# A change to a kernel

A Trainium2 kernel in raw Bass. Each change is traced through the code before it is run; then its result is given, and at the end why.

## The inputs

From the reference program:

~~~python
D_MODEL = 1024
BATCH = 1
SEQ = 512
DEPTH = 2
HEAD_DIM = 64
NSA_HEADS = 8
NSA_KV_GROUPS = 2
NSA_HPG = NSA_HEADS // NSA_KV_GROUPS
NSA_WIDTH = NSA_HEADS * HEAD_DIM
KV_WIDTH = NSA_KV_GROUPS * HEAD_DIM
CMP_BLOCK = 32
CMP_STRIDE = 16
CMP_HIDDEN = 128
SEL_BLOCK = 64
SEL_TOPK = 16
WINDOW = 512
Q_BLOCK = 128
GM_GROUPS = 8
GM_CHUNK = 128
GM_WIDTH = GM_GROUPS * HEAD_DIM
N_BRANCH = 2
D_FF = 2816
ROPE_THETA = 10000.0
EPS = 1e-6
NEG = -1e30
FORCE = 1e4
IN_SIZES = [NSA_WIDTH, 6 * KV_WIDTH, 3 * NSA_HEADS, 2 * GM_WIDTH, D_MODEL, D_MODEL]
IN_WIDTH = sum(IN_SIZES)
IN_SPLITS = np.cumsum(IN_SIZES)[:-1].tolist()
GRID_W = 64
CTX_LEN = 256
N_MIXERS = 2
N_POOL_GROUPS = 4
POOL_WINDOWS = (2, 4, 8, 16)
POOL_GROUP_DIM = D_MODEL // N_POOL_GROUPS
HEAD_DIM_2 = 128
N_Q_HEADS = D_MODEL // HEAD_DIM_2
N_KV_HEADS = 2
Q_PER_KV = N_Q_HEADS // N_KV_HEADS
QKV_DIM = (N_Q_HEADS + 2 * N_KV_HEADS) * HEAD_DIM_2
D_FF_2 = 4 * D_MODEL
N_MOD = 6
N_POOL_LAYERS = (DEPTH + 1) // 2
def setup_inputs(seed=0):
    out = dict(first_inputs(seed))
    for name, value in second_inputs(seed + 1).items():
        if name != "x":
            out[name + "_2"] = value
    return out
def setup_inputs(seed=0):
    import zlib
    import numpy as np
    out = dict(_drawn_inputs(seed))
    spreads = {}
    factors = {'cmp_pe': 7.724,
     'gm_ln_g': 4.613,
     'gm_ln_b': 4.607,
     'gm_bs': 3.21,
     'b_ada_2': 2.676,
     'g_mix_pre_2': 3.464,
     'g_mix_post_2': 2.702,
     'g_mlp_post_2': 2.881,
     'g_q_2': 8.0,
     'g_k_2': 8.0}
    for name, (base, spread) in spreads.items():
        noise = np.random.default_rng([zlib.crc32(name.encode()), seed]).standard_normal(out[name].shape)
        drawn = base * np.exp(spread * noise) if base else spread * noise
        out[name] = __import__('jax').numpy.asarray(drawn.astype(out[name].dtype))
    for name, factor in factors.items():
        out[name] = (out[name] * factor).astype(out[name].dtype)
    return out
~~~

## The kernel

This version passes the check below. Parts that the changes do not touch are left out, as marked.

~~~python
from contextlib import ExitStack
import numpy as np
import concourse.bass as bass
from concourse import mybir
F32 = mybir.dt.float32
F32R = mybir.dt.float32r
BF16 = mybir.dt.bfloat16
ALU = mybir.AluOpType
ACT = mybir.ActivationFunctionType
AX = mybir.AxisListType.X
D = 1024
KT = 8
S = 512
C = 256
NF = 22
NF2 = 32
EPS = 1e-6
ENGINES = ("pe", "act", "dve", "pool", "sp")
def ffn_chunks(nf):
    out, at = [], 0
    while at < nf:
        out.append((at, min(4, nf - at)))
        at += 4
    return out
def plan():
    out = []
    def cols(a, idx, r0, nk, c0, n, w):
        for c in range(c0, c0 + n, w):
            out.append((a, idx, r0, nk, c, min(w, c0 + n - c)))
    def ffn1(l, j):
        cs = ffn_chunks(NF)
        for i, (f0, nf) in enumerate(cs):
            for p in range(0, nf, 2):
                out.append(("ffn_w_in", (l, j), 0, KT, (f0 + p) * 128, 256))
                out.append(("ffn_w_in", (l, j), 0, KT, (NF + f0 + p) * 128, 256))
            for g0, ng in ([cs[i - 1]] if i else []) + ([(f0, nf)] if i == len(cs) - 1 else []):
                cols("ffn_w_out", (l, j), g0 * 128, ng, 0, D, 2048 // ng)
    def ffn2(l):
        cs = ffn_chunks(NF2)
        for i, (f0, nf) in enumerate(cs):
            cols("w_mlp_in_2", (l,), 0, KT, f0 * 128, nf * 128, 256)
            for g0, ng in ([cs[i - 1]] if i else []) + ([(f0, nf)] if i == len(cs) - 1 else []):
                cols("w_mlp_out_2", (l,), g0 * 128, ng, 0, D, 2048 // ng)
    for l in range(2):
# ... lines 45 to 67 left out
def ada_plan():
    out = [(1, l, m, True, False) for l in range(2) for m in range(9)]
    out += [(2, 0, m, True, True) for m in range(6)]
    out += [(2, 1, m, True, m < 2) for m in range(6)]
    return out
VEC = {}
def vec_layout():
    at, out = 0, {}
    for name, n in (("norm_g", 48), ("ada_b", 144), ("final_g", 8), ("b_ada_2", 96), ("g_mix_pre_2", 16),
                    ("g_mix_post_2", 16), ("g_mlp_pre_2", 16), ("g_mlp_post_2", 16), ("pool_scale_2", 8),
                    ("g_q_2", 1), ("g_k_2", 1), ("c", 8), ("c_2", 8), ("c_ctx_2", 8)):
        out[name] = at
        at += n
    return out, at
class Program:
    def __init__(self, nc, ctx):
        self.nc, self.ctx = nc, ctx
        self.queue = {e: [] for e in ENGINES}
        self.count = {e: 0 for e in ENGINES}
        self.sem = {e: ctx.enter_context(nc.semaphore("s_" + e)) for e in ENGINES}
        self.seen = {e: {} for e in ENGINES}
        self.dma_sems = {}
        self.n = 0
    def wait(self, e, *tokens):
        for t in tokens:
            if t is None:
                continue
            if isinstance(t, list):
                self.wait(e, *t)
                continue
            key, sem, val = t
            if self.seen[e].get(key, 0) < val:
                self.seen[e][key] = val
                self.queue[e].append(lambda g, sem=sem, val=val: g.wait_ge(sem, val))
    def op(self, e, fn, *tokens):
        self.wait(e, *tokens)
        self.count[e] += 1
        self.queue[e].append(lambda g, fn=fn, s=self.sem[e]: fn(g).then_inc(s, 1))
        return (e, self.sem[e], self.count[e])
    def quiet(self, e, fn, *tokens):
        self.wait(e, *tokens)
        self.queue[e].append(fn)
    def last(self, e):
        return (e, self.sem[e], self.count[e]) if self.count[e] else None
    def dma(self, e, name, out, in_, *tokens):
        self.wait(e, *tokens)
        if name not in self.dma_sems:
            self.dma_sems[name] = [self.ctx.enter_context(self.nc.semaphore("d_" + name)), 0]
        d = self.dma_sems[name]
        d[1] += 16
        self.queue[e].append(lambda g, s=d[0]: g.dma_start(out, in_).then_inc(s, 16))
        return ("d_" + name, d[0], d[1])
    def everyone(self):
        return [self.last(e) for e in ("pe", "act", "dve", "pool")]
    def barrier(self):
        now = self.everyone()
        for e in ENGINES:
            self.wait(e, now)
    def emit(self, block):
        def run(e):
            def body(g):
                for f in self.queue[e]:
                    f(g)
            return body
        block.tensor(run("pe"))
        block.scalar(run("act"))
        block.vector(run("dve"))
        block.gpsimd(run("pool"))
        block.sync(run("sp"))
def build(nc, A, out):
    ctx = ExitStack()
    P = Program(nc, ctx)
    slots = plan()
    adas = ada_plan()
    VEC, NV = vec_layout()
    names = [0]
    def sb(scope, name, shape, dt=F32):
        names[0] += 1
        return scope.enter_context(nc.sbuf_tensor(f"{name}_{names[0]}", shape, dt))
    with ctx:
        h = sb(ctx, "h", [128, KT, S])
        nH = sb(ctx, "nH", [128, KT, S], F32R)
        nL = sb(ctx, "nL", [128, KT, S], F32R)
        NR, NW, NA = 2, 4, 2
        raw = [sb(ctx, f"raw{i}", [128, 2048]) for i in range(NR)]
        WH = [sb(ctx, f"WH{i}", [128, 2048], F32R) for i in range(NW)]
        WL = [sb(ctx, f"WL{i}", [128, 2048], F32R) for i in range(NW)]
        araw = [sb(ctx, f"araw{i}", [128, 1024]) for i in range(NA)]
        aacc = [sb(ctx, f"aacc{i}", [128, 1024]) for i in range(2)]
        vec = sb(ctx, "vec", [128, NV])
        cs = sb(ctx, "cs", [128, 24])
        mods = sb(ctx, "mods", [128, 38 * 8])
        der = sb(ctx, "der", [128, 2, 32])
        ident = sb(ctx, "ident", [128, 128])
        ones = sb(ctx, "ones", [128, 128])
        epsc = sb(ctx, "epsc", [128, 1])
        tiny = sb(ctx, "tiny", [128, 64])
        banks = [ctx.enter_context(nc.psum_tensor(f"ps{i}", [128, 512], F32)) for i in range(8)]
        class Banks(dict):
            def __init__(self):
                super().__init__({b: None for b in range(8)})
                self.order = list(range(6))
            def __setitem__(self, b, token):
                super().__setitem__(b, token)
                if b < 6:
                    if b in self.order:
                        self.order.remove(b)
                    self.order.append(b)
        bank_free = Banks()
        def take():
            b = bank_free.order.pop(0)
            return b, bank_free[b]
        def mm(out_, lhsT, rhs, start, stop, *tokens, inc=False, **kw):
            f = lambda g: g.matmul(out_, lhsT, rhs, start=start, stop=stop, **kw)
            if inc:
                return P.op("pe", f, *tokens)
            P.quiet("pe", f, *tokens)
        def tr(out_, in_, idn, *tokens, inc=False):
            f = lambda g: g.transpose(out_, in_, idn)
            if inc:
                return P.op("pe", f, *tokens)
            P.quiet("pe", f, *tokens)
        def act(out_, in_, func, *tokens, **kw):
            return P.op("act", lambda g: g.activation(out_, in_, func, **kw), *tokens)
        def tt(out_, a, b, op, *tokens, e="dve"):
            return P.op(e, lambda g: g.tensor_tensor(out_, a, b, op), *tokens)
        def ts(out_, a, s1, s2, op0, op1, *tokens, e="dve"):
            if s2 is None:
                return P.op(e, lambda g: g.tensor_scalar(out_, a, s1, None, op0), *tokens)
            return P.op(e, lambda g: g.tensor_scalar(out_, a, s1, s2, op0, op1), *tokens)
        def stt(out_, a, s, b, op0, op1, *tokens):
            return P.op("dve", lambda g: g.scalar_tensor_tensor(out=out_, in0=a, scalar=s, in1=b, op0=op0, op1=op1),
                        *tokens)
        def cp(e, out_, in_, *tokens):
            if e == "act":
                return act(out_, in_, ACT.Copy, *tokens)
            return P.op(e, lambda g: g.tensor_copy(out_, in_), *tokens)
        t_vec = P.dma("sp", "vec", vec[:, :], A["vec"])
        t_id = P.dma("sp", "ident", ident[:, :], A["ident"])
        t_h = P.dma("sp", "h", h[:, :, :], A["xT"])
        t_ones = P.op("dve", lambda g: g.memset(ones[:, :], 1.0))
        t_eps = P.op("dve", lambda g: g.memset(epsc[:, :], EPS))
        t_cs = act(cs[:, :], vec[:, VEC["c"]:VEC["c"] + 24], ACT.Silu, t_vec)
        for e in ("pe", "act", "dve", "pool"):
            P.wait(e, t_vec, t_id, t_ones, t_eps, t_cs)
        def V(name, i=0, n=8):
            return vec[:, VEC[name] + i:VEC[name] + i + n]
        offs, at = [], 0
        for s in slots:
            offs.append(at)
            at += 128 * s[3] * s[5]
        W = A["wst"]
        st = dict(loaded=0, split=0, used=0)
        t_raw = [None] * len(slots)
        t_hi = [None] * len(slots)
        t_lo = [None] * len(slots)
        t_use = [None] * len(slots)
        def load(k):
            n = slots[k][3] * slots[k][5]
            src = W[offs[k]:offs[k] + 128 * n].rearrange("(p n) -> p n", p=128)
            free = [t_hi[k - NR], t_lo[k - NR]] if k >= NR else None
            t_raw[k] = P.dma("sp", f"raw{k % NR}", raw[k % NR][:, 0:n], src, free)
        def split(k):
            n = slots[k][3] * slots[k][5]
            free = t_use[k - NW] if k >= NW else None
            r, a, b = raw[k % NR], WH[k % NW], WL[k % NW]
            t_hi[k] = act(a[:, 0:n], r[:, 0:n], ACT.Copy, t_raw[k], free)
            t_lo[k] = tt(b[:, 0:n], r[:, 0:n], a[:, 0:n].bitcast(F32), ALU.subtract, t_raw[k], free, t_hi[k])
        def advance():
            done_ = next((i for i in range(st["used"] + 1) if i == st["used"] or t_use[i] is None))
            while st["split"] < min(done_ + NW, len(slots)):
                while st["loaded"] < min(st["split"] + NR, len(slots)):
                    if st["loaded"] >= NR and t_lo[st["loaded"] - NR] is None:
                        break
                    load(st["loaded"])
                    st["loaded"] += 1
                split(st["split"])
                st["split"] += 1
            while st["loaded"] < min(st["split"] + NR, len(slots)):
                load(st["loaded"])
                st["loaded"] += 1
        def slot(want):
            k = st["used"]
            assert slots[k][0] == want, (slots[k], want)
            advance()
            st["used"] += 1
            ada_step()
            _, _, _, nk, _, nc_ = slots[k]
            hi = WH[k % NW][:, 0:nk * nc_].rearrange("p (k c) -> p k c", k=nk)
            lo = WL[k % NW][:, 0:nk * nc_].rearrange("p (k c) -> p k c", k=nk)
            return k, hi, lo, [t_hi[k], t_lo[k]]
        def done(k, tok):
            t_use[k] = tok
        mod_col, c_ = {}, 0
        for b_, l_, m_, a1, a2 in adas:
            mod_col[(b_, l_, m_, 0)] = c_
            c_ += 8
            if a2:
                mod_col[(b_, l_, m_, 1)] = c_
                c_ += 8
        assert c_ <= 38 * 8
        ad = dict(step=0, loaded=0, pend=[])
        t_araw, t_aread, t_acc = {}, {}, [None, None]
        t_red = [None, None]
        acc_i = [0]
        t_mod = {}
        cur = {}
        def ada_load(j):
            t_araw[j] = P.dma("sp", f"araw{j % NA}", araw[j % NA][:, :], A["ast"][j], t_aread.get(j - NA))
        def ada_flush():
            for b, psb, t_pe, m, bias in ad["pend"]:
                t = tt(mods[:, m:m + 8], banks[b][:, 0:8], bias, ALU.add, t_pe)
                bank_free[b] = t
                t_mod[m] = t
            ad["pend"] = []
        def ada_step():
            j = ad["step"]
            if j >= 8 * len(adas):
                ada_flush()
                return
            while ad["loaded"] < min(8 * len(adas), j + NA):
                ada_load(ad["loaded"])
                ad["loaded"] += 1
            b_, l_, m_, a1, a2 = adas[j // 8]
            kt = j % 8
            if kt == 1:
                ada_flush()
            w = araw[j % NA]
            kinds = [0, 1] if a2 else [0]
            for q in kinds:
                if kt == 0:
                    cur[q] = acc_i[0]
                    acc_i[0] = (acc_i[0] + 1) % 2
                a = cur[q]
                col = (0 if b_ == 1 else 8 + 8 * q) + kt
                if kt == 0:
                    t = ts(aacc[a][:, :], w[:, :], cs[:, col:col + 1], None, ALU.mult, None, t_araw[j], t_red[a])
                else:
                    t = stt(aacc[a][:, :], w[:, :], cs[:, col:col + 1], aacc[a][:, :], ALU.mult, ALU.add,
                            t_araw[j], t_acc[a])
                t_acc[a] = t
            t_aread[j] = t
            ad["step"] += 1
            if kt == 7:
                for q in kinds:
                    a = cur[q]
                    b, free = take()
                    for f in range(8):
                        t_pe = mm(banks[b][:, f:f + 1], aacc[a][:, f * 128:f * 128 + 128], ones[:, 0:1], True, True,
                                  free, t_acc[a], inc=(f == 7))
                    t_red[a] = t_pe
                    bias = V("ada_b", l_ * 72 + m_ * 8) if b_ == 1 else V("b_ada_2", l_ * 48 + m_ * 8)
                    ad["pend"].append((b, None, t_pe, mod_col[(b_, l_, m_, q)], bias))
        def mod(b_, l_, m_, q=0):
            m = mod_col[(b_, l_, m_, q)]
            while m not in t_mod:
                if any(p[3] == m for p in ad["pend"]):
                    ada_flush()
                else:
                    ada_step()
            return mods[:, m:m + 8], t_mod[m]
        der_i = [0]
        der_read = [None, None]
        def scaled_gain(g, b_, l_, m_, q=0):
            sh, t1 = mod(b_, l_, m_, q)
            sc, t2 = mod(b_, l_, m_ + 1, q)
            i = der_i[0]
            der_i[0] = 1 - i
            G = der[:, i, 0:8]
            t = stt(G, sc, 1.0, g, ALU.add, ALU.mult, t1, t2, P.last("act"), P.last("dve"), P.last("pool"))
            return G, sh, [t, t1]
        def rstd(scope, tiles, toks, N, dim, pre="n"):
            sq = [sb(scope, f"sq{i}", [128, N]) for i in range(2)]
            ssum = sb(scope, "ssum", [128, N])
            dg = sb(scope, "dg", [128, N])
            t_add = [None] * len(tiles)
            for i, (x, tk) in enumerate(zip(tiles, toks)):
                o = ssum if len(tiles) == 1 else sq[i % 2]
                t = act(o[:, :], x, ACT.Square, tk, t_add[i - 2] if i >= 2 else None)
                if i == 0:
                    t_first = t
                    t_add[0] = t
                elif i == 1:
                    t_add[0] = t_add[1] = tt(ssum[:, :], sq[0][:, :], sq[1][:, :], ALU.add, t_first, t)
                else:
                    t_add[i] = tt(ssum[:, :], ssum[:, :], sq[i % 2][:, :], ALU.add, t, t_add[i - 1])
            t_sum = t_add[-1]
            nt = N // 128
            b, free = take()
            for j in range(nt):
                t = mm(banks[b][:, j:j + 1], ssum[:, j * 128:j * 128 + 128], ones[:, 0:1], True, True,
                       free, t_sum, inc=(j == nt - 1))
            s = sb(scope, "rs", [128, 8])
            t = act(s[:, 0:nt], banks[b][:, 0:nt], ACT.Sqrt, t, bias=epsc[:, 0:1], scale=1.0 / dim)
            bank_free[b] = t
            t = P.op("dve", lambda g: g.reciprocal(s[:, 4:4 + nt], s[:, 0:nt]), t)
            for j in range(nt):
                td = ts(dg[:, j * 128:j * 128 + 128], ident[:, :], s[:, 4 + j:5 + j], None, ALU.mult, None, t)
            b, free = take()
            t = mm(banks[b][:, 0:N], ones[:, :], dg[:, :], True, True, free, td, inc=True)
            return b, t
        def halves(dH, dL, y, tok, free=None):
            t1 = act(dH, y, ACT.Copy, tok, free)
            t2 = tt(dL, y, dH.bitcast(F32), ALU.subtract, tok, t1, free)
            return [t1, t2]
        def normed(tiles, toks, N, G, Sh, t_gs, keep=None):
            outs = []
            with ExitStack() as sc:
                P.barrier()
                b, t_r = rstd(sc, tiles, toks, N, D)
                t_ = [sb(sc, f"t{i}", [128, N]) for i in range(2)]
                y_ = [sb(sc, f"y{i}", [128, N]) for i in range(2)]
                ty = [None] * len(tiles)
                tl = [None] * len(tiles)
                th = [None] * len(tiles)
                for i, x in enumerate(tiles):
                    t, y = t_[i % 2], y_[i % 2]
                    fr = [ty[i - 2], th[i - 2]] if i >= 2 else None
                    t1 = tt(t[:, :], x, banks[b][:, 0:N], ALU.mult, t_r, toks[i], fr)
                    if i == len(tiles) - 1:
                        bank_free[b] = t1
                    sh = Sh[:, i:i + 1] if Sh is not None else None
                    if keep is not None:
                        if sh is None:
                            ty[i] = th[i] = ts(keep(i), t[:, :], G[:, i:i + 1], None, ALU.mult, None, t1, t_gs)
                        else:
                            ty[i] = th[i] = act(keep(i), t[:, :], ACT.Identity, t1, t_gs, scale=G[:, i:i + 1], bias=sh)
                        outs.append(ty[i])
                        continue
                    th[i] = act(nH[:, i, 0:N], t[:, :], ACT.Identity, t1, t_gs, scale=G[:, i:i + 1], bias=sh)
                    ty[i] = ts(y[:, :], t[:, :], G[:, i:i + 1], sh, ALU.mult, ALU.add, t1, t_gs,
                               tl[i - 2] if i >= 2 else None, e="pool")
                    tl[i] = tt(nL[:, i, 0:N], y[:, :], nH[:, i, 0:N].bitcast(F32), ALU.subtract, ty[i], th[i])
                    outs.append([th[i], tl[i]])
            return outs
        def groups(k, hi, lo, tw, xH, xL, tx, N, each=None):
            nk = hi.shape[1]
            res = []
            for c in range(hi.shape[2] // 128):
                b, free = take()
                cc = slice(c * 128, c * 128 + 128)
                for i in range(nk):
                    for n, (w, x) in enumerate(((hi, xH), (hi, xL), (lo, xH))):
                        t = mm(banks[b][:, 0:N], w[:, i, cc], x(i), i == 0 and n == 0, i == nk - 1 and n == 2,
                               free, tw, tx[i], inc=(i == nk - 1 and n == 2))
                res.append((b, t))
                if c == hi.shape[2] // 128 - 1:
                    done(k, t)
                if each:
                    each(c, b, t)
            return res
        def wide(sl, xH, xL, tx, N):
            cols, res = [], []
            for (k, hi, lo, tw) in sl:
                for c in range(hi.shape[2] // 128):
                    b, free = take()
                    cols.append((b, free, k, hi, lo, tw, slice(c * 128, c * 128 + 128)))
            nk = sl[0][1].shape[1]
            toks = {}
            for i in range(nk):
                for b, free, k, hi, lo, tw, cc in cols:
                    for n, (w, x) in enumerate(((hi, xH), (hi, xL), (lo, xH))):
                        t = mm(banks[b][:, 0:N], w[:, i, cc], x(i), i == 0 and n == 0, i == nk - 1 and n == 2,
                               free, tw, tx[i], inc=(i == nk - 1 and n == 2), skip_group_check=True)
                    toks[b] = t
            for b, free, k, *_ in cols:
                res.append((b, toks[b]))
                done(k, toks[b])
            return res
        nHk = lambda N: (lambda i: nH[:, i, 0:N])
        nLk = lambda N: (lambda i: nL[:, i, 0:N])
        def ffn(nf, w_in, w_out, tx, N, gated, sink):
            with ExitStack() as sc:
                P.barrier()
                hH = sb(sc, "hH", [128, 2, 4, N], F32R)
                hL = sb(sc, "hL", [128, 2, 4, N], F32R)
                a_ = [sb(sc, f"a{i}", [128, N]) for i in range(2)]
                y_ = [sb(sc, f"hy{i}", [128, N]) for i in range(2)]
                chunks = ffn_chunks(nf)
                t_hid = {}
                t_out = {}
                rd = [None, None]
                ra = [None, None]
                n_ = [0]
                def hidden(ci):
                    f0, cn = chunks[ci]
                    free_h = t_out.get(ci - 2)
                    for p in range(0, cn, 2):
                        ta, us = {}, {}
                        def first(i, b, t):
                            u = us[i] = n_[0] % 2
                            n_[0] += 1
                            ta[i] = act(a_[u][:, :], banks[b][:, 0:N], ACT.Silu if gated else ACT.Relu, t, ra[u])
                            bank_free[b] = ta[i]
                            if not gated:
                                finish(i, tt(y_[u][:, :], a_[u][:, :], a_[u][:, :], ALU.mult, ta[i], rd[u]))
                        def second(i, b, t):
                            u = us[i]
                            ty = tt(y_[u][:, :], a_[u][:, :], banks[b][:, 0:N], ALU.mult, ta[i], t, rd[u])
                            bank_free[b] = ty
                            finish(i, ty)
                        def finish(i, ty):
                            u = us[i]
                            ra[u] = ty
                            rd[u] = halves(hH[:, ci % 2, p + i, :], hL[:, ci % 2, p + i, :], y_[u][:, :], ty, free_h)
                            t_hid[(ci, p + i)] = rd[u]
                        if ci == 0 and p == 0:
                            res = wide([slot(w_in) for _ in range(2 if gated else 1)], nHk(N), nLk(N), tx, N)
                            for i in range(2):
                                first(i, *res[i])
                            for i in range(2 if gated else 0):
                                second(i, *res[2 + i])
                        else:
                            groups(*slot(w_in), nHk(N), nLk(N), tx, N, first)
                            if gated:
                                groups(*slot(w_in), nHk(N), nLk(N), tx, N, second)
                def outp(ci):
                    f0, cn = chunks[ci]
                    tx_ = [t_hid[(ci, f)] for f in range(cn)]
                    o = 0
                    while o < 8:
                        q = slot(w_out)
                        def each(c, b, t):
                            bank_free[b] = sink(ci == 0, o + c, b, t)
                        res = groups(*q, lambda i: hH[:, ci % 2, i, :], lambda i: hL[:, ci % 2, i, :], tx_, N, each)
                        o += len(res)
                    t_out[ci] = res[-1][1]
                for ci in range(len(chunks)):
                    hidden(ci)
                    if ci:
                        outp(ci - 1)
                outp(len(chunks) - 1)
        th = [t_h] * 8
        htiles = [h[:, i, :] for i in range(8)]
        def add_to_h(gate_of):
            got = []
            def sink(first, o, b, t):
                if not got:
                    got.extend(gate_of())
                gate, t_g = got
                th[o] = stt(h[:, o, :], banks[b][:, :], gate[:, o:o + 1], h[:, o, :], ALU.mult, ALU.add, t, t_g, th[o])
                return th[o]
            return sink
        def ffn_block1(l, j):
            G, Sh, tg = scaled_gain(V("norm_g", (l * 3 + 2 * j) * 8), 1, l, 6 * j)
            tx = normed(htiles, th, S, G, Sh, tg)
            def half_gate():
                g, t_g = mod(1, l, 6 * j + 2)
                gh = der[:, j, 16:24]
                return gh, ts(gh, g, 0.5, None, ALU.mult, None, t_g, P.last("dve"))
            ffn(NF, "ffn_w_in", "ffn_w_out", tx, S, True, add_to_h(half_gate))
        def rope(b, t, N, cosT, sinT, dst, tmp, rot, t_tab, frees):
            for q in range(4):
                d0, s0 = 32 * q, 32 * (q ^ 1)
                tr_ = act(rot[d0:d0 + 32, 0:N], banks[b][s0:s0 + 32, 0:N], ACT.Copy, t, frees)
            t1 = tt(tmp[:, 0:N], banks[b][:, 0:N], cosT, ALU.mult, t, t_tab, frees, tr_)
            bank_free[b] = t1
            t2 = tt(rot[:, 0:N], rot[:, 0:N], sinT, ALU.mult, tr_, t_tab)
            return tt(dst, tmp[:, 0:N], rot[:, 0:N], ALU.add, t1, t2)
# ... lines 527 to 575 left out
                    def each(i, b, t):
                        bank_free[b] = sink(False, o + i, b, t)
                    groups(*q, lambda i: mH[:, i, :], lambda i: mL[:, i, :], t_m, S, each)
            ph.close()
        def attention1(l, tx, yaH, yaL):
# ... lines 581 to 596 left out
            with ExitStack() as sc:
# ... lines 598 to 602 left out
                R = sb(sc, "R", [128, 16, 62])
                RH = sb(sc, "RH", [128, 16, 62], F32R)
                RL = sb(sc, "RL", [128, 16, 62], F32R)
# ... lines 606 to 609 left out
                t_ctab = P.dma("sp", "ctab", ctab[:, :, :], A["crope"])
                t_pe = P.dma("sp", "pe", pe_[:, :, :], A["pe"][l])
                t_w2 = P.dma("sp", "w2", w2[:, :], A["w2"][l])
                t_vt = [None, None]
# ... lines 614 to 618 left out
                for i in range(3):
# ... lines 620 to 634 left out
                    bank_free[b2] = tv
                    bt, free = take()
                    for j in range(4):
                        t_v = tr(banks[bt][:, j * 128:j * 128 + 128], vx[:, j * 128:j * 128 + 128], ident[:, :],
                                 free, tv, inc=(j == 3))
                    t_vt[i - 1] = cp("act", Vt[i - 1][:, :, :], banks[bt][:, :].rearrange("p (a b) -> p a b", a=4), t_v)
                    bank_free[bt] = t_vt[i - 1]
# ... lines 642 to 646 left out
                k, hi, lo, tw = slot("mix_w_in")
                b, free = take()
                for j in range(4):
                    tok_ = slice(j * 128, j * 128 + 128)
                    for i in range(8):
                        for n, (x, w) in enumerate(((nH, hi), (nL, hi), (nH, lo))):
                            t = mm(banks[b][:, j * 32:j * 32 + 24], x[:, i, tok_], w[:, i, 0:24],
                                   i == 0 and n == 0, i == 7 and n == 2, free, tw, tx[i],
                                   inc=(j == 3 and i == 7 and n == 2))
                done(k, t)
                t_gate = act(gate[:, :, :], banks[b][:, 0:128].rearrange("p (a b) -> p a b", a=4)[:, :, 0:24],
# ... lines 658 to 660 left out
                for j in range(2):
# ... lines 662 to 666 left out
                    pb = pe_[:, j, :].unsqueeze(2).broadcast_to([128, 16, 62])
                    tc_ = tt(R[:, :, :], R[:, :, :], pb, ALU.add, tc_, t_pe)
                    r = halves(RH[:, :, :], RL[:, :, :], R[:, :, :], tc_, t_R)
                    k, hi, lo, tw = slot("cmp_w1")
                    b, free = take()
                    for i in range(16):
                        for n, (w, x) in enumerate(((hi, RH), (hi, RL), (lo, RH))):
                            t = mm(banks[b][:, 0:62], w[:, i, :], x[:, i, :], i == 0 and n == 0, i == 15 and n == 2,
                                   free, tw, r, inc=(i == 15 and n == 2))
                    done(k, t)
                    t_R = [t] + r
                    t = act(hc[:, j, :], banks[b][:, 0:62], ACT.Silu, t)
                    bank_free[b] = t
                    if j == 0:
                        b, free = take()
                        t = mm(banks[b][:, 0:62], w2[:, 0:128], hc[:, 0, :], True, True, free, t, t_w2, inc=True)
                        for qd in range(4):
                            d0, s0 = 32 * qd, 32 * (qd ^ 1)
# ... lines 685 to 693 left out
                    else:
                        b, free = take()
                        for g in range(2):
                            t = mm(banks[b][0:31, 64 * g:64 * g + 64], hc[:, 1, 31 * g:31 * g + 31], w2[:, 128:192],
                                   True, True, free, t, t_w2, inc=(g == 1)) or t
                        tz = P.op("dve", lambda g: g.memset(vc[:, :], 0.0))
                        t_vc = cp("dve", vc[0:31, :], banks[b][0:31, 0:128], t, tz)
# ... lines 701 to 703 left out
            PT = [sb(ph, f"PT{i}", [128, S]) for i in range(2)]
# ... lines 705 to 714 left out
            U = len(units)
# ... lines 716 to 723 left out
            def score(u):
                hh, br, qt = units[u]
                hf, g = hh % 2, hh // 4
                ps_ = slice(64 * hf, 64 * hf + 64)
                b, free = take()
                if br == 0:
                    for x in range(4):
                        mm(banks[b][:, 32 * x:32 * x + 32], q[ps_, hh // 2, 128 * x:128 * x + 128], kc[ps_, g, :],
                           x == 0, False, free, wait_c, skip_group_check=True)
                    t = mm(banks[b][:, 0:128], idb[:, :], cneg[:, :], False, True, skip_group_check=True, inc=True)
                    i = ntok["c"] % 2
                    ntok["c"] += 1
# ... lines 736 to 750 left out
                K = (ko if hf == g else ks)[br - 1]
                mm(banks[b][:, 0:nk], q[ps_, hh // 2, 128 * qt:128 * qt + 128], K[ps_, 0:nk], True, False,
                   free, wait_c, skip_group_check=True)
                t = mm(banks[b][:, nk - 128:nk], idb[:, :], negm[:, :], False, True, skip_group_check=True, inc=True)
                i = ntok["i"] % 4
                ntok["i"] += 1
                mx, sm, rr = st_[:, i, 0:1], st_[:, i, 1:2], st_[:, i, 2:3]
                t = P.op("dve", lambda e: e.tensor_reduce(mx, banks[b][:, 0:nk], AX, ALU.max, negate=True),
                         t, p_free.get(i))
                t = act(Pb[i][:, 0:nk], banks[b][:, 0:nk], ACT.Exp, t, bias=mx, accum_out=sm)
                bank_free[b] = t
                t = P.op("dve", lambda e: e.reciprocal(rr, sm), t)
# ... lines 763 to 765 left out
            def turn(u):
                hh, br, qt = units[u]
                t, i = sP[u]
                b, free = take()
                if br == 0:
                    for x in range(4):
                        tp = tr(banks[b][0:32, 128 * x:128 * x + 128], Pc[i][:, x, :], ident[:, :], free, t,
                                inc=(x == 3))
                    pc_free[i] = tp
                    j = ntok["cj"] % 2
# ... lines 776 to 780 left out
                for x in range(qt + 1):
                    tp = tr(banks[b][:, 128 * x:128 * x + 128], Pb[i][:, 128 * x:128 * x + 128], ident[:, :], free, t,
                            inc=(x == qt))
                p_free[i] = tp
                j = ntok["j"] % 2
# ... lines 786 to 790 left out
            def value(u):
# ... lines 792 to 797 left out
                if br == 0:
                    pct_free[j] = mm(banks[ob][ps_, :], vc[:, 64 * g:64 * g + 64], PcT[j][:, :], True, False,
                                     t, o_free[ob], skip_group_check=True, inc=True)
                    return
                for x in range(qt + 1):
                    tp = mm(banks[ob][ps_, 128 * qt:128 * qt + 128], Vt[br - 1][:, x, 64 * g:64 * g + 64],
                            PT[j][:, 128 * x:128 * x + 128], False, last and x == qt, t, skip_group_check=True,
                            inc=(x == qt))
                pt_free[j] = tp
                if last and hf == 1:
# ... lines 808 to 822 left out
        def gmlp(l, tx, ybH, ybL):
            with ExitStack() as sc:
# ... lines 825 to 840 left out
                def each(i, b, t):
                    f = 2 * m + i
                    d = uu[:, f, :] if f < 4 else vf[:, f - 4, :]
                    t = act(d, banks[b][:, :], ACT.Gelu_apprx_tanh, t)
                    bank_free[b] = t
                    if f < 4:
                        t_u[f] = t
                    else:
                        t_v[f - 4] = t
# ... lines 850 to 852 left out
                for tt_ in range(4):
                    b, free = take()
                    for f in range(4):
                        t = tr(banks[b][:, f * 128:f * 128 + 128], vf[:, f, tt_ * 128:tt_ * 128 + 128], ident[:, :],
                               free, t_v[f], inc=(f == 3))
                    s = stt_[:, tt_, :]
                    t0 = t
                    t = P.op("dve", lambda g, s=s, b=b: g.bn_stats(s[:, 0:6], banks[b][:, :]), t)
                    t = P.op("dve", lambda g, s=s: g.bn_aggr(s[:, 6:8], s[:, 0:6]), t)
                    t = act(s[:, 8:9], s[:, 7:8], ACT.Sqrt, t, bias=epsc[:, 0:1])
                    t = P.op("dve", lambda g, s=s: g.reciprocal(s[:, 9:10], s[:, 8:9]), t)
                    t = ts(vn[:, tt_, :], banks[b][:, :], s[:, 6:7], s[:, 9:10], ALU.subtract, ALU.mult, t)
# ... lines 865 to 868 left out
                for f in range(4):
                    b, free = take()
                    for hf in range(2):
                        for tt_ in range(4):
                            g = 2 * f + hf
                            t = mm(banks[b][64 * hf:64 * hf + 64, tt_ * 128:tt_ * 128 + 128],
                                   vn[:, tt_, 64 * g:64 * g + 64], wT[:, g, :], tt_ == 0, tt_ == 3, free, t_w, t_n[tt_],
                                   skip_group_check=True, inc=(hf == 1 and tt_ == 3))
                    v = vf[:, f, :].rearrange("p (a b) -> p a b", a=4)
                    t = tt(v, banks[b][:, :].rearrange("p (a b) -> p a b", a=4),
# ... lines 879 to 919 left out
                def sink(first, o, b, t):
                    if first:
                        tm[o] = cp("dve", ma[:, o, :], banks[b][:, 0:N], t)
                    else:
                        tm[o] = tt(ma[:, o, :], ma[:, o, :], banks[b][:, 0:N], ALU.add, t, tm[o])
                    return tm[o]
# ... lines 926 to 928 left out
        def pool_block(x, tx_, N, q, cnt):
            G, Sh, tg = scaled_gain(V("g_mix_pre_2"), 2, 0, 0, q)
            with ExitStack() as sc:
# ... lines 932 to 944 left out
                for f in range(8):
                    g = f // 2
                    src, t, lo, hi = hp[:, f, :], [tn[f], t_z], 0, N + 16
                    for lev in range(g + 1):
                        a = 1 if lev == 0 else 2 ** (lev - 1)
                        b_ = 0 if lev == 0 else 2 ** (lev - 1)
                        lo, hi = lo + a, hi - b_
                        d = s_[lev % 2]
                        t = tt(d[:, lo:hi], src[:, lo - a:hi - a], src[:, lo + b_:hi + b_], ALU.add, t, prev)
                        src = d
                    o = s_[(g + 1) % 2]
# ... lines 956 to 974 left out
        T = S + C
        G, Sh, tg = scaled_gain(V("g_mix_pre_2", 8), 2, 1, 0, 1)
        with ExitStack() as ph:
# ... lines 978 to 982 left out
            Q = sb(ph, "Q", [128, 8, S])
# ... lines 984 to 994 left out
            def head_norm(b, t, N, dst, gain, roped):
# ... lines 996 to 998 left out
                bank_free[b] = [t0, t1]
                b1, free = take()
                for j in range(nt):
                    t = mm(banks[b1][:, j:j + 1], ssq[:, j * 128:j * 128 + 128], ones[:, 0:1], True, True, free, t1,
                           inc=(j == nt - 1))
                t = act(srs[:, 0:nt], banks[b1][:, 0:nt], ACT.Sqrt, t, bias=epsc[:, 0:1], scale=1.0 / 128)
                bank_free[b1] = t
                t = P.op("dve", lambda g: g.reciprocal(srs[:, 4:4 + nt], srs[:, 0:nt]), t)
                for j in range(nt):
                    td = ts(sdg[:, j * 128:j * 128 + 128], ident[:, :], srs[:, 4 + j:5 + j], None, ALU.mult, None, t)
                b2_, free = take()
                t = mm(banks[b2_][:, 0:N], ones[:, :], sdg[:, 0:N], True, True, free, td, inc=True)
                if not roped:
                    t = tt(dst, qx[:, 0:N], banks[b2_][:, 0:N], ALU.mult, t, t0)
                    bank_free[b2_] = t
# ... lines 1014 to 1026 left out
            def values(b, t, N, hd, base):
                tv = cp("act", vT[:, 0:N], banks[b][:, 0:N], t, fr["vT"])
                bank_free[b] = tv
                bt, free = take()
                for j in range(N // 128):
                    t = tr(banks[bt][:, j * 128:j * 128 + 128], vT[:, j * 128:j * 128 + 128], ident[:, :], free, tv,
                           inc=(j == N // 128 - 1))
                fr["vT"] = t
                t = cp("dve", Vtk[:, base:base + N // 128, hd * 128:hd * 128 + 128],
                       banks[bt][:, 0:N].rearrange("p (a b) -> p a b", b=128), t)
                bank_free[bt] = t
                t_V.append(t)
# ... lines 1039 to 1046 left out
            for m in range(4):
                for i, (b, t) in enumerate(groups(*slot("w_qkv_2"), nHk(S), nLk(S), tx, S)):
                    t_Q[2 * m + i] = head_norm(b, t, S, Q[:, 2 * m + i, :], gq, True)
            for i, (b, t) in enumerate(groups(*slot("w_qkv_2"), nHk(S), nLk(S), tx, S)):
                t_K.append(head_norm(b, t, S, KTt[:, i, C:T], gk, True))
            for i, (b, t) in enumerate(groups(*slot("w_qkv_2"), nHk(S), nLk(S), tx, S)):
                values(b, t, S, i, 2)
# ... lines 1054 to 1056 left out
            PT = sb(ph, "PTb", [128, 2, T])
            yo = sb(ph, "yo2", [128, 2, S])
            st2 = sb(ph, "st2", [128, 4, 8])
            SC = 128 ** -0.5
# ... lines 1061 to 1066 left out
            def score2(u):
# ... lines 1068 to 1072 left out
                for part, (c0, n) in enumerate(((0, 384), (384, 384))):
                    b, free = take()
                    t = mm(banks[b][:, 0:n], Q[:, hh, 128 * qt:128 * qt + 128], KTt[:, kv, c0:c0 + n], True, True,
                           free, t_K, t_Q[hh], inc=True)
                    bk.append(b)
                    tk.append(P.op("dve", lambda g, o=(m1, m2)[part], b=b, n=n: g.tensor_reduce(
                        o, banks[b][:, 0:n], AX, ALU.max), t, p_free.get(i)))
                t = tt(mm_, m1, m2, ALU.max, tk)
                t = ts(mm_, mm_, -SC, None, ALU.mult, None, t)
                ta = act(Pb[i][:, 0:384], banks[bk[0]][:, 0:384], ACT.Exp, t, bias=mm_, scale=SC, accum_out=s1)
                bank_free[bk[0]] = ta
                tb = act(Pb[i][:, 384:768], banks[bk[1]][:, 0:384], ACT.Exp, t, bias=mm_, scale=SC, accum_out=s2)
                bank_free[bk[1]] = tb
                t = tt(rr, s1, s2, ALU.add, ta, tb)
# ... lines 1087 to 1089 left out
            def turn2(u):
                i, j = u % 3, u % 2
                t = []
                for part in range(2):
                    b, free = take()
                    for x in range(3):
                        c = 3 * part + x
                        tp = tr(banks[b][:, 128 * x:128 * x + 128], Pb[i][:, 128 * c:128 * c + 128], ident[:, :],
                                free, sP[u], inc=(x == 2))
                    e = "act" if part else "dve"
                    tq = cp(e, PT[:, j, 384 * part:384 * part + 384], banks[b][:, 0:384], tp, pt_free.get(j))
# ... lines 1101 to 1104 left out
            def value2(u):
                hh, qt = units[u]
                kv, j, ob = hh // 4, u % 2, 6 + hh % 2
                for x in range(6):
                    tp = mm(banks[ob][:, 128 * qt:128 * qt + 128], Vtk[:, x, 128 * kv:128 * kv + 128],
                            PT[:, j, 128 * x:128 * x + 128], qt == 0 and x == 0, qt == 3 and x == 5, sT[u], t_V,
                            o_free[ob] if qt == 0 else None, skip_group_check=True, inc=(x == 5))
                pt_free[j] = tp
                if qt == 3:
# ... lines 1114 to 1118 left out
            U = len(units)
# ... lines 1120 to 1133 left out
                def each(i, b, t):
                    tm[2 * m + i] = cp("act", ym[:, 2 * m + i, :], banks[b][:, :], t)
                    bank_free[b] = tm[2 * m + i]
# ... lines 1137 to 1141 left out
        P.wait("sp", t_end)
        assert st["used"] == len(slots), (st, len(slots))
        block = ctx.enter_context(nc.Block())
        P.emit(block)
def tables():
# ... lines 1147 to 1152 left out
    def rope(pos):
        ang = (pos.astype(f)[None, :] * inv[p % 32][:, None]).astype(f)
        return np.cos(ang).astype(f), (np.sin(ang).astype(f) * sign).astype(f)
# ... lines 1156 to 1173 left out
    c["cneg"] = cn.reshape(128, 128)
    row = np.ones((128, 4), f)
    row[:31, 0] = 0.0
    c["rowok"] = row
# ... lines 1178 to 1184 left out
_IN = {"ident": (128, 128), "rope1": (128, 4, S), "crope": (128, 2, 32), "rope2": (128, 2, S), "msk": (128, 128),
       "rowok": (128, 4), "cnt": (128, 4, S), "cntc": (128, 4, C)}
def kernel(**inputs):
# ... lines 1188 to 1191 left out
    I = {k: np.asarray(v) for k, v in inputs.items()}
# ... lines 1193 to 1199 left out
    def fm(a):
        r, n = a.shape
        return np.ascontiguousarray(a.T.reshape(n // 128, 128, r).transpose(1, 0, 2))
# ... lines 1203 to 1205 left out
    for a, idx, r0, nk, c0, n in plan():
        w = I[a][idx]
        if a == "cmp_w1":
            b = w.reshape(2, 16, 64, 128).transpose(0, 2, 1, 3)
        elif a == "w_pool_2":
            b = w.reshape(8, 128, 256).transpose(1, 0, 2)
        else:
# ... lines 1213 to 1215 left out
    parts = []
    for b_, l, m, _, _ in ada_plan():
        w = I["ada_w" if b_ == 1 else "w_ada_2"][l][:, m * 1024:(m + 1) * 1024]
        parts.append(w.reshape(8, 128, 1024))
    arrays["ast"] = np.concatenate(parts)
# ... lines 1221 to 1231 left out
    A = {}
    for n, a in arrays.items():
        A[n] = nc.dram_tensor(f"in_{n}", a.shape, _mybir.dt.from_np(a.dtype), kind="ExternalInput").ap()
    out = nc.dram_tensor("out_0", (128, 8, S), F32, kind="ExternalOutput").ap()
# ... lines 1236 to 1240 left out
~~~

## The check

Each version is built for the chip and then run in the instruction-level simulator with its race detector on. The run must end, and the outputs must be finite and agree with the reference within bounds. A version can fail by a data race, a semaphore race, a deadlock, NaN or inf, wrong values, a read of memory that it has not written, or a refusal by the build. The simulator fills memory that was never written with NaN and refuses most reads of bytes that still belong to an earlier tile.

## Change 1, to the kernel above

~~~diff
--- before.py
+++ after.py
@@ -266,7 +266,7 @@
                 mod_col[(b_, l_, m_, 1)] = c_
                 c_ += 8
         assert c_ <= 38 * 8
-        ad = dict(step=0, loaded=0, pend=[])
+        ad = dict(step=0, loaded=0, red=[], pend=[])
         t_araw, t_aread, t_acc = {}, {}, [None, None]
         t_red = [None, None]
         acc_i = [0]
@@ -283,14 +283,18 @@
         def ada_step():
             j = ad["step"]
             if j >= 8 * len(adas):
-                ada_flush()
+                if not ad["red"]:
+                    ada_flush()
+                ada_reduce()
                 return
             while ad["loaded"] < min(8 * len(adas), j + NA):
                 ada_load(ad["loaded"])
                 ad["loaded"] += 1
             b_, l_, m_, a1, a2 = adas[j // 8]
             kt = j % 8
-            if kt == 1:
+            if kt == (0 if len(ad["red"]) > 1 or a2 else 1):
+                ada_reduce()
+            if kt == 3:
                 ada_flush()
             w = araw[j % NA]
             kinds = [0, 1] if a2 else [0]
@@ -309,19 +313,23 @@
             t_aread[j] = t
             ad["step"] += 1
             if kt == 7:
-                for q in kinds:
-                    a = cur[q]
-                    b, free = take()
-                    for f in range(8):
-                        t_pe = mm(banks[b][:, f:f + 1], aacc[a][:, f * 128:f * 128 + 128], ones[:, 0:1], True, True,
-                                  free, t_acc[a], inc=(f == 7))
-                    t_red[a] = t_pe
-                    bias = V("ada_b", l_ * 72 + m_ * 8) if b_ == 1 else V("b_ada_2", l_ * 48 + m_ * 8)
-                    ad["pend"].append((b, None, t_pe, mod_col[(b_, l_, m_, q)], bias))
+                ad["red"] = [(cur[q], b_, l_, m_, q) for q in kinds]
+        def ada_reduce():
+            for a, b_, l_, m_, q in ad["red"]:
+                b, free = take()
+                for f in range(8):
+                    t_pe = mm(banks[b][:, f:f + 1], aacc[a][:, f * 128:f * 128 + 128], ones[:, 0:1], True, True,
+                              free, t_acc[a], inc=(f == 7))
+                t_red[a] = t_pe
+                bias = V("ada_b", l_ * 72 + m_ * 8) if b_ == 1 else V("b_ada_2", l_ * 48 + m_ * 8)
+                ad["pend"].append((b, None, t_pe, mod_col[(b_, l_, m_, q)], bias))
+            ad["red"] = []
         def mod(b_, l_, m_, q=0):
             m = mod_col[(b_, l_, m_, q)]
             while m not in t_mod:
-                if any(p[3] == m for p in ad["pend"]):
+                if any(mod_col[r[1:]] == m for r in ad["red"]):
+                    ada_reduce()
+                elif any(p[3] == m for p in ad["pend"]):
                     ada_flush()
                 else:
                     ada_step()
~~~

### Trace

1. The diff, hunk by hunk.
 - `ad` gains a list `red=[]`.
 - The tail of `ada_step` (`j >= 8 * len(adas)`) now flushes only if `red` is empty, then calls `ada_reduce()`.
 - The flush at `kt == 1` becomes a reduce at kt 0 or 1, and a flush at `kt == 3`.
 - At `kt == 7` the matmuls are gone from that place; `red` receives `(cur[q], b_, l_, m_, q)` per kind.
 - The new `ada_reduce` takes a bank from 0..5, queues eight one-column matmuls from `aacc[a]`, sets `t_red[a]`, appends to `pend` and empties `red`.
 - `mod` gains a branch that reduces if its column is in `red`.
 - No buffer, semaphore or shape is added.

2. Names and keys. `r[1:]` of `(a, b_, l_, m_, q)` is `(b_, l_, m_, q)`, which is exactly the key form of `mod_col[(b_, l_, m_, 0)]`. `ada_reduce` is defined after `ada_step` but inside `build`, before `slot` or `mod` is called for the first time, so the closure finds it. The bias expression uses the tuple's own `b_, l_, m_`, not those of the current step. Names hold.

3. Is `aacc[a]` overwritten before its postponed reduction? The first 18 groups have one kind. Group 0 gets `cur[0] = 0`, group 1 gets 1, group 2 gets 0.
 - Step 7 (kt 7): `red = [(0, 1, 0, 0, 0)]`.
 - Step 8 (kt 0, `a2` False): the test is `kt == 1`, so no reduce. The DVE writes `aacc[1]` with `t_red[1]` None, and nothing has read `aacc[1]` yet.
 - Step 9 (kt 1): the reduce finds `red` empty, since `mod(1, 0, 0)` called `ada_reduce` for `aacc[0]` before step 8. `t_acc[0]` was then still step 7's token.
 - Step 16 (kt 0 of group 2): the DVE writes `aacc[0]` through `ts(..., t_araw[j], t_red[a])`, and `t_red[0]` was set in that `ada_reduce`, with its increment on the eighth matmul. The Trainium skill's tensor engine page states that matmuls complete in program order, so that one increment covers all eight reads.
The alternation closes this for single groups.

4. The passage to double groups. Group 17 is single: 17 is odd, so `a = 1`, and `acc_i` is back at 0. Group 18 is `(2, 0, 0, True, True)`. At its kt 0, `a2` is True, so the reduce of `aacc[1]` comes before the loop over `kinds`. Then `cur[0] = 0`, `cur[1] = 1`, and both `ts` wait on `t_red[0]` (group 16, reduced at kt 1 of group 17) and `t_red[1]` (just set).
 Groups 18 to 25 are double (six of `(2,0)`, two of `(2,1)`). Each starts with `len(red) == 2`, so it reduces at kt 0 first. Group 26 has `a2` False but `len(red) > 1`, so the reduce is again at kt 0, before `aacc[0]` is rewritten. At kt 1 the condition picks 1 and reduces an empty list, a no-op. Group 27 follows group 26, single after single, as in step 3. No overwrite.

5. Is the accumulation itself still ordered? For kt > 0, `stt` waits on `t_acc[a]`, the token of its own accumulator's last write; `cur` is altered only at kt 0. The reduce uses the `a` stored in the tuple, not `cur`, so group g+1's reassignment cannot mislead it.

6. The PSUM side. `ada_reduce` takes `b, free` and its matmuls wait on `free` and `t_acc[a]`. The eight matmuls have start set on different columns of one bank. The Trainium skill's PSUM page says that such a start clears bits and not data over the bank, so earlier columns survive, and none of them accumulates. The reader is `tt(mods[:, m:m + 8], banks[b][:, 0:8], bias, ALU.add, t_pe)`, waiting on `t_pe`, and only then does `bank_free[b] = t` return the bank to `order`. Between reduce and flush the bank is out of `order`, so no other `take()` can hand it out. DVE and PE do not meet in it.

7. Do the held banks exhaust `order`, whose `pop(0)` would fail at build? There are six entries. For single groups, one bank is held, mostly from kt 1 to kt 3 of the next group. For doubles, two are held from kt 0 to kt 3, three steps instead of the earlier span from kt 7 to kt 1.
 Can `pend` hold more than one group's banks? The flush at kt 3 precedes the next reduce, which is at the earliest at the next kt 0; a reduce from `mod` takes entries out of `red`, so they are not taken twice, and the loop then flushes because `p[3] == m`. So at most two banks are held.
 Largest printed demand: `wide` in the gated `ffn` evaluates both `slot(w_in)` calls first, then takes 2 x 2 = 4 banks. 4 + 2 = 6, which fits exactly. Then `first` and `second` return all four. `groups` without `each` holds 2; `head_norm` frees `b` before taking `b1`, and frees `b1` before `b2_`; that is at most 2 + 2. A lazy `gate_of()` inside a sink can run `mod` while `groups` holds its current bank: 1 + 2. `turn2` and `score2` hold few, though partly left out. Whether any omitted call to `wide` takes more than four cannot be seen. On the printed lines the pool suffices.

8. Does `mod` end? First use: `mod(1, 0, 0)` with everything empty calls `ada_step` eight times; `red` then holds the column, `ada_reduce` moves it to `pend`, `ada_flush` sets `t_mod[m]`. Next `mod(1, 0, 1)` starts at step 8, with `red` empty, so the reduce at kt 1 and the flush at kt 3 do nothing.
 Last group, 29: after step 239, `red` holds `(a, 2, 1, 5, 0)`. A further `slot` finds `j >= 240`: `red` is non-empty, so no flush, then reduce. The following call flushes. If `mod` asks earlier, its two branches do both. If a column is in `pend`, it is flushed; if neither, it is in a later step. No endless loop, and no column is lost, since reads of `mods` go through `mod`.

9. Is a bias or `mods` value read early? `scaled_gain` waits on `t1, t2` from `t_mod`, and `half_gate` on `t_g`. These are DVE tokens set by the flush, so a later flush only makes the `mod` loop do more work.

10. Deadlock. Every token a new instruction waits on (`t_acc[a]`, `free`, `t_red[a]`, `t_pe`) belongs to an operation already appended to a queue. With in-order queues and waits that only point backwards in issue order, no cycle can form. The araw ring is unchanged: `t_aread[j] = t` follows the last DVE read, and `ada_load` waits on `t_aread.get(j - NA)`. Semaphores still count one increment per operation through `P.op`, and `t_pe` is the non-None return of the `f == 7` matmul.

11. Weighing. No fault was found. The riskiest new access is the postponed PE read of `aacc[a]` while the DVE starts the next group; it is closed by `kt == (0 if len(ad["red"]) > 1 or a2 else 1)` with the alternating `acc_i`, and by `t_red[a]` on the rewriting `ts`. The residual doubt is bank count in omitted lines, where the longer hold by double groups could matter. The forecast is a pass.

Verdict before the run: it passes the check (chance of passing: 92 in 100).

### Result

The version passed the check.

## Why change 1 passed

A near version failed with a data race:

~~~text
RaceCondition: Single-core race (core 0)
WRITE(aacc1_17) without proper synchronization with prior op READ(aacc1_17) which is PE instruction #6792, but this WRITE is only synchronized with PE instructions through #6791.
Prior Instruction I-7458 :  PE Matmult wait:S[s_dve]>=1080 out=[dt.float32@ps2_set:[[512, 128], [1, 1]]] in=[dt.float32@ones_23_set:[[128, 128], [1, 1]], dt.float32@aacc1_17_set:[[1024, 128], [1, 128]]] start_tensor_calc=True stop_tensor_calc=True tile_size=(128, 128) tile_position=(0, 0) 
[cut]
~~~

From that version to this one:

~~~diff
--- before.py
+++ after.py
@@ -293,5 +293,5 @@
             b_, l_, m_, a1, a2 = adas[j // 8]
             kt = j % 8
-            if kt == (0 if len(ad["red"]) > 1 else 1):
+            if kt == (0 if len(ad["red"]) > 1 or a2 else 1):
                 ada_reduce()
             if kt == 3:
~~~

The weak point is the change from single-kind to double-kind groups. Group 17 accumulates in `aacc[1]` and leaves one entry in `red`; group 18 has `a2` True, so at its kt 0 it claims `aacc[0]` and `aacc[1]` together. The alternation that protects a postponed reduction between single groups no longer helps. The `or a2` in `if kt == (0 if len(ad["red"]) > 1 or a2 else 1):` makes `ada_reduce()` run first, so `t_red[1]` is fresh when `ts(..., t_araw[j], t_red[a])` rewrites `aacc[1]`.

Without `or a2`, the reduction waits until kt 1 of group 18. The kt 0 `ts` then replaces group 17's sums, ordered only after an older `t_red[1]`. The late matmuls read `aacc[1]`, and the kt 1 `stt` rewrites it with waits on `t_araw[j]` and `t_acc[a]`, not on `t_red[a]`. The message names a WRITE of `aacc1_17` against a PE Matmult READ of it with the `ones_23` operand. The part shown, which is cut, does not print the writing instruction; this `stt` is the likely one.

The rule comes from the code and the message: a rewrite of an accumulator on the DVE needs a wait covering the PE reads queued before it. Only the `ts` at kt 0 carries that wait.

On a chip. No chip run of this version is shown, and a pass in the simulator leaves that open.

The trace in hindsight. The forecast was right. Step 4 decided it: it ran group 17 into group 18 and found that `a2` puts the reduction of `aacc[1]` before the loop over `kinds`; step 3 covered the single groups, step 5 the later `stt` writes. Recounted, 18 single groups, eight double ones (18 to 25) and four single ones give 30 groups and 240 steps, as the trace has it.

One sentence of step 4 is false: it says that each of groups 18 to 25 starts with `len(red) == 2`, but group 18 starts with the single entry left by group 17 and reduces at kt 0 only because of `a2`, as the paragraph before it says; groups 19 to 25 follow a double group. The conclusion of step 4 does not rest on that sentence.

Step 7's bank count, 4 + 2 = 6, rests partly on left-out lines, as it said; the pass settles that `order` was not exhausted in this build. Step 8's list of `mod` calls also depends on callers not all printed, but its loop argument holds for any order.

To carry over. When a reader of a rotating accumulator is postponed into the next group, check the places where a group begins to claim more accumulators than the one before: the postponed read must be queued before the first rewrite, and that rewrite needs a wait covering it.
